# A change to a kernel

A Trainium2 kernel in raw Bass. Each change is traced through the code before it is run; then its result is given, and at the end why.

## The inputs

From the reference program:

~~~python
D_MODEL = 1024
BATCH = 1
SEQ = 512
DEPTH = 2
EPS = 1e-6
N_MEM = 256
HEAD_DIM = 64
X_HEADS = 4
X_WIDTH = X_HEADS * HEAD_DIM
MIX_WIDTH = D_MODEL
TM_WIDTH = MIX_WIDTH - X_WIDTH
LRU_WIDTH = TM_WIDTH
LRU_BLOCKS = 4
LRU_BLOCK = LRU_WIDTH // LRU_BLOCKS
CONV_WIDTH = 4
LRU_C = 8.0
LRU_IN = 2 * LRU_WIDTH + X_WIDTH
DSA_HEADS = TM_WIDTH // HEAD_DIM
DSA_V_DIM = 128
IDX_HEADS = 4
IDX_DIM = 64
TOPK_MAX = 256
Q_BLOCK = 128
DSA_SIZES = (DSA_HEADS * HEAD_DIM, HEAD_DIM, DSA_V_DIM, IDX_HEADS * IDX_DIM, IDX_DIM, IDX_HEADS, X_WIDTH)
DSA_IN = int(sum(DSA_SIZES))
DSA_SPLITS = tuple(int(c) for c in np.cumsum(DSA_SIZES)[:-1])
REL_BUCKETS = 32
REL_MAX_DIST = 128
N_GROUPS = 4
EXPERTS_PER_GROUP = 8
N_EXPERTS = N_GROUPS * EXPERTS_PER_GROUP
TOP_K_IN_GROUP = 2
D_EXPERT = 512
MOE_BLOCK = 128
N_LRU_LAYERS = (DEPTH + 1) // 2
N_DSA_LAYERS = DEPTH // 2
kernel_name = "hybrid_rglru_dsa_memxattn_hmoe"
~~~

The reference program's inputs, by name, type and shape:

~~~text
x: float32 [1, 512, 1024]
mem: float32 [1, 256, 1024]
norm_mix: float32 [2, 1024]
norm_ffn: float32 [2, 1024]
mem_norm: float32 [2, 1024]
w_mem_kv: float32 [2, 1024, 512]
xq_norm: float32 [2, 64]
xk_norm: float32 [2, 64]
w_out: float32 [2, 1024, 1024]
lru_w_in: float32 [1, 1024, 1792]
lru_conv_w: float32 [1, 4, 768]
lru_conv_b: float32 [1, 768]
lru_w_a: float32 [1, 4, 192, 192]
lru_b_a: float32 [1, 768]
lru_w_x: float32 [1, 4, 192, 192]
lru_b_x: float32 [1, 768]
lru_lambda: float32 [1, 768]
dsa_w_in: float32 [1, 1024, 1540]
dsa_q_norm: float32 [1, 64]
dsa_k_norm: float32 [1, 64]
dsa_w_uv: float32 [1, 12, 128, 64]
rel_bias: float32 [32, 12]
moe_w_group: float32 [2, 1024, 4]
moe_b_group: float32 [2, 4]
moe_w_router: float32 [2, 1024, 32]
moe_b_router: float32 [2, 32]
moe_w_gate: float32 [2, 32, 1024, 512]
moe_w_up: float32 [2, 32, 1024, 512]
moe_w_down: float32 [2, 32, 512, 1024]
~~~

## The kernel

This version passes the check below. Parts that the changes do not touch are left out, as marked.

~~~python
from contextlib import ExitStack
import numpy as np
import concourse.bass as bass
from concourse import mybir
F32 = mybir.dt.float32
BF16 = mybir.dt.bfloat16
I32 = mybir.dt.int32
U32 = mybir.dt.uint32
ALU = mybir.AluOpType
ACT = mybir.ActivationFunctionType
AX = mybir.AxisListType
P = 128
D = 1024
KD = D // P
S = 512
NT = S // P
M = 256
EPS = 1e-6
XH, HD = 4, 64
XW = XH * HD
LRU = D - XW
NC = LRU // P
LB = LRU // 4
CONV = 4
HEADS = LRU // HD
VD = 128
TOPK = min(256, S // 4)
W0 = 2 * LRU + XW
IH = 4
C_Q, C_K, C_V = 0, LRU, LRU + HD
C_QI = C_V + VD
C_KI = C_QI + IH * HD
C_WI = C_KI + HD
C_XQ = C_WI + IH
W1 = C_XQ + XW
NB, MAXD = 32, 128
NG, EG = 4, 8
NE = NG * EG
FE = 512
KF = FE // P
CAP = 64
NBLK = S // CAP
OVMAX = 2 * S // CAP
NS = 3
R = NG + NE
BIG = -1.0e30
TAKEN = -3.0e38
NOTOK = 4096.0
R_CW, R_CB, R_BA, R_BX, R_LAM = 0, CONV * NC, (CONV + 1) * NC, (CONV + 2) * NC, (CONV + 3) * NC
R_XQ = (CONV + 4) * NC
NPRM = R_XQ + 6
def bucket_onehot():
    d = S - 1 - np.arange(S + P, dtype=np.int64)
    d = np.maximum(d, 0)
    df = np.maximum(d, 1).astype(np.float32)
    half = NB // 2
    large = half + (np.log(df / np.float32(half)) / np.float32(np.log(MAXD / half)) * np.float32(NB - half)).astype(np.int32)
    b = np.where(d < half, d, np.minimum(large, NB - 1))
    return (np.arange(NB)[:, None] == b[None, :]).astype(np.float32)
class Jobs:
    def __init__(self):
        self.number, self.reader, self.before = {}, [], []
        self.count = {"act": 0, "dve": 0}
    def add(self, name, reader):
        self.number[name] = len(self.reader)
        self.reader.append(reader)
        self.count[reader] += 1
        self.before.append(dict(self.count))
    def emptied(self, name):
        n = self.number[name]
        return self.reader[n], self.before[n][self.reader[n]]
def attention_groups():
    return [(qb, g) for qb in range(NT) for g in range(HEADS // 4)]
def pt_reader(qb, g, s):
    return "act" if (s + g) % 2 else "dve"
def plan():
    j = Jobs()
    j.add("params", "act")
    j.add("bias0", "act")
    j.add("bias1", "act")
    for L in range(2):
# ... lines 82 to 86 left out
        for mt in range(2):
            j.add(f"{L}.memV.{mt}", "act")
        for t in range(NT):
            for h in range(2):
                j.add(f"{L}.xT.{t}.{h}", "dve")
        if L == 0:
            for name in ("sq.memK", "xq.0", "xq.1", "xs.0", "sq.xq.0", "xs.1", "sq.xq.1"):
                j.add(f"0.{name}", "act")
            for c in range(2, NC):
                j.add(f"0.xs.{c}", "act")
            for c in range(NC):
                j.add(f"0.gate.{c}", "act")
            for c in range(NC):
                j.add(f"0.ra.{c}", "act")
                j.add(f"0.rx.{c}", "act")
        else:
            j.add("1.sq.memK", "act")
            j.add("1.ki", "act")
            j.add("1.qi.0", "act")
            j.add("1.sq.ki", "act")
            j.add("1.qi.1", "act")
# ... lines 108 to 149 left out
def hybrid_trunk(nc, a, out):
    jobs = plan()
    scratch_bias = nc.dram_tensor("scratch_bias", (HEADS, S + P), F32).ap()
    scratch_rep = nc.dram_tensor("scratch_rep", (P, HEADS, S + P), F32).ap()
    scratch_xn = [nc.dram_tensor(f"scratch_xn{L}", (S, D), F32).ap() for L in range(2)]
    scratch_tab = [nc.dram_tensor(f"scratch_tab{L}", (S * NE, 2), F32).ap() for L in range(2)]
    scratch_ov = nc.dram_tensor("scratch_ov", (2, OVMAX, 2), I32)
    onehot_dram = nc.inline_tensor(bucket_onehot(), name="bucket_onehot")
    with ExitStack() as ctx:
        def sb(name, shape, dt=F32):
            return ctx.enter_context(nc.sbuf_tensor(name, shape, dt))
        def sem(name):
            return ctx.enter_context(nc.semaphore(name))
        SLOT = 3 * KD * FE
# ... lines 164 to 166 left out
        mix = sb("mix", [P, 8, S])
# ... lines 168 to 171 left out
        before = sb("before", [P, P], BF16)
# ... lines 173 to 182 left out
        prm = sb("prm", [P, NPRM])
        eps = sb("eps", [P, 1])
        gains = sb("gains", [P, 6, KD])
# ... lines 186 to 203 left out
        ps = ctx.enter_context(nc.psum_tensor("ps", [P, 8, 512], F32))
        def area(at, *shape, dt=F32):
            n = int(np.prod(shape))
            words = n if dt == F32 else n // 2
            v = arena[:, at:at + words]
            if dt != F32:
                v = v.bitcast(dt)
            if len(shape) == 1:
                return v
            names = "abcd"[:len(shape)]
            return v.rearrange(f"p ({' '.join(names)}) -> p {' '.join(names)}", **dict(zip(names[1:], shape[1:])))
        w_out = area(NS * SLOT - KD * D, KD, D)
        w_in = [area(NS * SLOT - KD * D - KD * W0, KD, W0), area(NS * SLOT - KD * D - KD * W1, KD, W1)]
# ... lines 217 to 219 left out
        mem = area(4096, 2, D)
        memT = area(6144, KD, M)
        xs = area(8192, NC, S + CONV - 1)
        gate_w = area(11284, 2, 2, 3, LB)
        xc = area(0, NC, S)
        xqT = [area(3072, 2, S), area(5120, 2, S)]
# ... lines 226 to 249 left out
        onehot = flatT[:, 512:768].bitcast(BF16)
# ... lines 251 to 254 left out
        hT = flatT[:, 2560:2816].rearrange("p (j n) -> p j n", j=KF)
        flatM = mix[:, :, :].rearrange("p a b -> p (a b)")
        xg = [flatM[0:CAP, s * D:(s + 1) * D] for s in range(NS)]
        y_rest = flatM[:, NS * D:NS * D + 512]
        HALF = [slice(0, CAP), slice(CAP, P)]
        route_area = flatT[:, 2816:4096]
        ld = {n: sem(f"ld_{n}") for n in ["mem", "x", "prm", "onehot", "gains", "broute", "wkv", "win", "wg",
                                          "wout", "wr", "bias", "wuv", "tab", "ovl"]}
        filled = sem("filled")
        emptied = {"act": sem("emptied_act"), "dve": sem("emptied_dve")}
        consts = sem("consts")
        act_line, dve_line, pool_line = sem("act_line"), sem("dve_line"), sem("pool_line")
        row_sums = sem("row_sums")
        rows_normed = sem("rows_normed")
        sq_ready = sem("sq_ready")
        feat_normed = sem("feat_normed")
        gain_ready = sem("gain_ready")
        xc_ready = sem("xc_ready")
        lru_tanh = sem("lru_tanh")
        lru_log = sem("lru_log")
        lru_exp = sem("lru_exp")
        lru_var = sem("lru_var")
        lru_root = sem("lru_root")
        lru_y = sem("lru_y")
        lru_par_a, lru_par_d = sem("lru_par_a"), sem("lru_par_d")
        dots_used = sem("dots_used")
        causal = sem("causal")
        masked = sem("masked")
        x_max = sem("x_max")
# ... lines 284 to 309 left out
        def wait_alone(eng, s, value):
            eng.wait_ge(s, value)
            eng.nop(nofuse=True)
        def wait_filled(eng, name):
            eng.wait_ge(filled, jobs.number[name] + 1)
        def wait_emptied(eng, name):
            who, n = jobs.emptied(name)
            eng.wait_ge(emptied[who], n)
        def bank(name):
            return ps[:, jobs.number[name] % 8, :]
        class Line:
            def __init__(self, eng, s):
                self.eng, self.s, self.n = eng, s, 0
            def step(self, ins):
                ins.then_inc(self.s, 1)
                self.n += 1
            def settle(self):
                self.eng.wait_ge(self.s, self.n)
            def link(self, ins):
                self.step(ins)
                self.settle()
        rows = {}
        for L in range(2):
# ... lines 333 to 338 left out
        def rs_view(key):
            return rsb[int(key[0])][:, feats[key] % 2, :]
        slot_base = [[0, 0, 0], [11, 11, 10]]
        block = ctx.enter_context(nc.Block())
        @block.sync
        def _(sp):
            sp.dma_start(x[:], a["x"][0].rearrange("(t p) d -> p t d", p=P)).then_inc(ld["x"], 16)
            def expert_weights(L, e, s, before_):
                wg, wu, wd = slots[s]
                if before_ is not None:
                    sp.wait_ge(m["gu_psum"], before_)
                sp.dma_start(wg, a["moe_w_gate"][L, bass.ds(e, 1)].rearrange("a (p k) n -> p (a k) n", k=KD)).then_inc(gu_landed[s], 16)
                sp.dma_start(wu, a["moe_w_up"][L, bass.ds(e, 1)].rearrange("a (p k) n -> p (a k) n", k=KD)).then_inc(gu_landed[s], 16)
                if before_ is not None:
                    sp.wait_ge(m["y_psum"], before_)
                sp.dma_start(wd, a["moe_w_down"][L, bass.ds(e, 1)].rearrange("a (p j) n -> p (a j) n", j=KF)).then_inc(d_landed[s], 16)
            for L in range(2):
                if L:
                    sp.wait_ge(moe_done, L)
                sp.dma_start(mem, a["mem"][0].rearrange("(t p) d -> p t d", p=P)).then_inc(ld["mem"], 16)
                sp.dma_start(w_kv, a["w_mem_kv"][L].rearrange("(p k) n -> p k n", k=KD)).then_inc(ld["wkv"], 16)
                w = a["lru_w_in"][0] if L == 0 else a["dsa_w_in"][0]
                sp.dma_start(w_in[L], w.rearrange("(p k) n -> p k n", k=KD)).then_inc(ld["win"], 16)
                if L == 0:
                    for g, src in enumerate((a["lru_w_a"][0], a["lru_w_x"][0])):
                        for pair in range(2):
                            even, odd = src[2 * pair], src[2 * pair + 1]
                            sp.dma_start(gate_w[:, g, pair, 0, :], even[0:128, :]).then_inc(ld["wg"], 16)
                            sp.dma_start(gate_w[0:64, g, pair, 1, :], even[128:LB, :]).then_inc(ld["wg"], 16)
                            sp.dma_start(gate_w[64:128, g, pair, 1, :], odd[0:64, :]).then_inc(ld["wg"], 16)
                            sp.dma_start(gate_w[:, g, pair, 2, :], odd[64:LB, :]).then_inc(ld["wg"], 16)
                else:
                    sp.wait_ge(bias_spread, 16)
# ... lines 372 to 407 left out
                with sp.If(n_ov > 0):
                    sp.wait_ge(m["y_psum"], NE * (L + 1))
                    with sp.Fori(0, n_ov) as i:
                        e = sp.value_load(ov_list[0:1, bass.ds(i * 2, 1)], min_val=0, max_val=NE - 1)
                        r = sp.value_load(ov_list[0:1, bass.ds(i * 2 + 1, 1)], min_val=0, max_val=(NBLK - 1) * CAP * NE + NE - 1)
                        wg, wu, wd = slots[0]
                        sp.dma_start(wg, a["moe_w_gate"][L, bass.ds(e, 1)].rearrange("a (p k) n -> p (a k) n", k=KD)).then_inc(o["landed"], 16)
                        sp.dma_start(wu, a["moe_w_up"][L, bass.ds(e, 1)].rearrange("a (p k) n -> p (a k) n", k=KD)).then_inc(o["landed"], 16)
                        sp.dma_start(wd, a["moe_w_down"][L, bass.ds(e, 1)].rearrange("a (p j) n -> p (a j) n", j=KF)).then_inc(o["landed"], 16)
# ... lines 417 to 427 left out
        def _(pool):
# ... lines 429 to 459 left out
            def scale_rows(buf, inv, n_heads, width):
                ins = None
                for h in range(n_heads):
                    ins = pool.tensor_scalar(buf[:, h, 0:width], buf[:, h, 0:width], inv[:, h:h + 1], 1.0, ALU.mult, ALU.mult)
                return ins
            def gather(L, e, s, n, first):
                if not first:
                    wait_alone(pool, m["xt_psum"], n - 2)
                pool.tensor_copy(idx[:, s:s + 1], tabS[0:CAP, e, 0:1] if isinstance(e, int) else
                                 tabS[0:CAP, bass.ds(e, 1), 0:1].rearrange("p a b -> p (a b)")).then_inc(idx_ready, 1)
                wait_alone(pool, idx_ready, n + 1)
                pool.indirect_dma_start(out=xg[s], out_offset=None, in_=scratch_xn[L],
                                        in_offset=bass.IndirectOffsetOnAxis(ap=idx[:, s:s + 1], axis=0),
                                        bounds_check=S - 1, oob_is_err=False).then_inc(gathered[s], 16)
            for L in range(2):
# ... lines 475 to 500 left out
                N = (NE + 1) * L
# ... lines 502 to 522 left out
        def _(act):
# ... lines 524 to 559 left out
            def row_norm(L, kind, n, src, junk, ready):
                for t in range(n):
                    ready(t)
                    k = rows[L, kind, t]
                    c = small[:, k % 8:k % 8 + 1]
                    if k > 8:
                        act.wait_ge(rows_normed, k - 8)
                    line.link(act.activation(junk(t), src(t), ACT.Square, accum_out=c))
                    act.activation(c, c, ACT.Sqrt, bias=eps[:, 0:1], scale=1.0 / D).then_inc(row_sums, 1)
            def raw(L, name, dst, width=512, square=True):
                wait_filled(act, f"{L}.{name}")
                act.activation(dst, bank(f"{L}.{name}")[:, 0:width], ACT.Copy).then_inc(emptied["act"], 1)
            def squares(key, dst, jobs_read):
                n = feats[key]
                if n > 2:
                    k2 = [f for f, v in feats.items() if v == n - 2][0]
                    wait_filled(act, k2[0] + ".sq" + k2[1:])
                for jn in jobs_read:
                    wait_emptied(act, jn)
                act.activation(sqb[int(key[0])][:, n % 2, :], dst, ACT.Square).then_inc(sq_ready, 1)
            def roots(key):
                n = feats[key]
                jn = key[0] + ".sq" + key[1:]
                wait_filled(act, jn)
                if n > 2:
                    act.wait_ge(feat_normed, n - 2)
                act.activation(rs_view(key), bank(jn), ACT.Sqrt, bias=eps[:, 0:1], scale=1.0 / HD).then_inc(emptied["act"], 1)
            for L in range(2):
                def mem_ready(t):
                    if t == 0:
                        act.wait_ge(ld["mem"], 16 * (L + 1))
                def x_ready(t):
                    if t == 0:
                        act.wait_ge(ld["x"], 16)
# ... lines 594 to 602 left out
                squares(f"{L}.memK", kraw, [f"{L}.memK.1"])
                roots(f"{L}.memK")
                if L == 0:
                    def conv_input(c):
                        wait_filled(act, f"0.xs.{c}")
                        act.activation(xs[:, c, CONV - 1:], bank(f"0.xs.{c}"), ACT.Copy).then_inc(emptied["act"], 1)
                    for c in range(2):
                        raw(0, f"xq.{c}", xqT[0][:, c, :])
                        squares(f"0.xq.{c}", xqT[0][:, c, :], [f"0.xq.{c}"])
                    for c in range(2):
                        conv_input(c)
                        roots(f"0.xq.{c}")
                    for c in range(2, NC):
                        conv_input(c)
                    for c in range(NC):
                        wait_filled(act, f"0.gate.{c}")
                        act.activation(mix[:, c, :], bank(f"0.gate.{c}"), ACT.Gelu_apprx_tanh).then_inc(emptied["act"], 1)
                    for c in range(NC):
                        b = lru[:, c % 2]
                        wait_filled(act, f"0.ra.{c}")
                        if c >= 2:
                            act.wait_ge(lru_y, c - 1)
                        if c == 0:
                            act.wait_ge(gain_ready, 1)
                            act.wait_ge(feat_normed, feats["0.xq.1"])
                        act.activation(b[:, 0, :], bank(f"0.ra.{c}"), ACT.Tanh, bias=small[:, 80 + c:81 + c], scale=0.5).then_inc(emptied["act"], 1)
                        wait_filled(act, f"0.rx.{c}")
                        act.activation(b[:, 2, :], bank(f"0.rx.{c}"), ACT.Tanh, bias=small[:, 86 + c:87 + c], scale=0.5).then_inc(emptied["act"], 1)
                        act.wait_ge(lru_log, c + 1)
                        act.activation(b[:, 1, :], b[:, 0, :], ACT.Tanh).then_inc(lru_tanh, 1)
                        act.wait_ge(lru_tanh, c + 1)
                        act.activation(b[:, 0, :], b[:, 0, :], ACT.Exp).then_inc(lru_exp, 1)
                        act.wait_ge(lru_var, c + 1)
                        act.activation(b[:, 1, :], b[:, 1, :], ACT.Sqrt).then_inc(lru_root, 1)
                else:
                    raw(1, "ki", kiT)
                    squares("1.ki", kiT, ["1.ki"])
                    raw(1, "qi.0", qiT[:, 0, :])
                    roots("1.ki")
                    raw(1, "qi.1", qiT[:, 1, :])
                    wait_filled(act, "1.v")
                    act.activation(v_sb[:, :, :], bank("1.v").rearrange("p (t n) -> p t n", t=NT), ACT.Copy).then_inc(emptied["act"], 1)
                    wait_filled(act, "1.wi")
                    act.activation(wi_sb[:, :, :], bank("1.wi")[:, 0:NT * IH].rearrange("p (t n) -> p t n", t=NT), ACT.Copy,
                                   scale=HD ** -0.5 * IH ** -0.5).then_inc(emptied["act"], 1)
                    for qb in range(1, NT):
                        n = (qb + 1) * P
                        for h in range(IH):
# ... lines 651 to 653 left out
                            if k >= 3:
                                act.wait_ge(dots_used, k - 2)
                            act.activation(relu[:, k % 3, 0:n], bank(jn)[:, 0:n], ACT.Relu).then_inc(emptied["act"], 1)
                    last = None
                    for name in ["k"] + [f"q.{c}" for c in range(NC)] + ["xq.0", "xq.1"]:
# ... lines 659 to 665 left out
                for t in range(NT + 1):
                    if t < NT:
# ... lines 668 to 671 left out
                        for h in range(XH):
# ... lines 673 to 676 left out
                            if h >= 2:
                                ins.then_inc(emptied["act"], 1)
                    if t:
                        jn = f"{L}.xp.{t - 1}.0"
                        wait_filled(act, jn)
                        if t >= 3:
                            wait_filled(act, f"{L}.xo.{t - 3}")
                        act.activation(PT_sb[L][:, (t - 1) % 2, 0, :], bank(jn), ACT.Copy).then_inc(emptied["act"], 1)
                if L == 1:
                    gs = attention_groups()
# ... lines 687 to 711 left out
                def split(q, n):
                    for h in range(2):
                        ins = act.activation(y_hm[h][HALF[h], :], ps[HALF[h], 3, :], ACT.Copy)
                        ins.then_inc(q["y_high"], 1)
                    for h in range(2):
                        act.wait_ge(q["y_rest"], n * 2 + (1 + h))
                        act.activation(y_hm[h][HALF[1 - h], :], y_rest[HALF[1 - h], :], ACT.Copy).then_inc(q["y_mid"], 1)
                def expert(n, first=False):
                    act.wait_ge(m["gu_psum"], n + 1)
                    act.activation(silu[CAP:2 * CAP, :], ps[0:CAP, 1, :], ACT.Silu).then_inc(m["silu_done"], 1)
                    act.wait_ge(m["ht_psum"], n + 1)
                    act.activation(hT, ps[:, 2, 0:KF * CAP].rearrange("p (j n) -> p j n", j=KF), ACT.Copy).then_inc(m["ht_sbuf"], 1)
                    act.wait_ge(m["y_psum"], n + 1)
                    if not first:
                        act.wait_ge(m["c_psum"], n * NT)
                    split(m, n)
# ... lines 728 to 743 left out
        def _(pe):
            state = {"n": 0}
            def open_bank(name):
                n = jobs.number[name]
                assert n == state["n"], (name, n, state)
                state["n"] += 1
                if n >= 8:
                    who = jobs.reader[n - 8]
                    pe.wait_ge(emptied[who], jobs.before[n - 8][who])
                return ps[:, n % 8, :]
            def product(name, pairs, cols=slice(0, 512), part=slice(0, P), close=True, b=None):
                b = open_bank(name) if b is None else b
                for i, (l, r) in enumerate(pairs):
                    ins = pe.matmul(b[part, cols], l, r, start=i == 0, stop=i == len(pairs) - 1)
                if close:
                    ins.then_inc(filled, 1)
                return b
            def transposes(name, src, parts=P, n=4, first=0, step=KD):
                b = open_bank(name)
                for k in range(n):
                    ins = pe.transpose(b[:, k * P:(k + 1) * P], src[:, first + k::step][:, 0:P], ident[:])
                ins.then_inc(filled, 1)
            def norm_sum(key):
                n = feats[key]
                pe.wait_ge(sq_ready, n)
                product(key[0] + ".sq" + key[1:], [(ones_head[:], sqb[int(key[0])][:, n % 2, :])])
            pe.wait_ge(consts, 1)
            pe.wait_ge(ld["prm"], 16 * 13)
            b = open_bank("params")
            pe.transpose(b[:, 0:NPRM], prm_rows[:, :], ident[0:NPRM, 0:NPRM]).then_inc(filled, 1)
            pe.wait_ge(ld["onehot"], 32)
            for h in range(2):
                product(f"bias{h}", [(flatT[0:NB, 2048:2048 + HEADS], flatT[0:NB, 1024 + h * 320:1024 + (h + 1) * 320])],
                        cols=slice(0, 320), part=slice(0, HEADS))
            for L in range(2):
                for mt in range(2):
                    pe.wait_ge(rows_normed, rows[L, "mem", mt])
                    for h in range(2):
                        transposes(f"{L}.memT.{mt}.{h}", mem[:, mt, :], first=4 * h)
                pe.wait_ge(ld["wkv"], 16 * (L + 1))
                wait_emptied(pe, f"{L}.memT.1.1")
                for c in range(2):
# ... lines 786 to 789 left out
                for t in range(NT):
                    pe.wait_ge(rows_normed, rows[L, "mix", t])
                    for h in range(2):
                        transposes(f"{L}.xT.{t}.{h}", xn[:, t, :], first=4 * h)
                norm_sum(f"{L}.memK")
                pe.wait_ge(ld["win"], 16 * (L + 1))
                wait_emptied(pe, f"{L}.xT.{NT - 1}.1")
                def project(name, c0, width=P):
                    product(f"{L}.{name}", [(w_in[L][:, k, c0:c0 + width], xT[:, k, :]) for k in range(KD)])
                def project_twice(name, c0):
                    b = open_bank(f"{L}.{name}")
                    for k in range(KD):
                        for h in range(2):
                            ins = pe.matmul(b[h * HD:(h + 1) * HD, :], w_in[L][:, k, c0:c0 + HD], xT[:, k, :],
                                            start=k == 0, stop=k == KD - 1)
                    ins.then_inc(filled, 1)
                if L == 0:
                    project("xq.0", 2 * LRU)
                    project("xq.1", 2 * LRU + P)
                    project("xs.0", 0)
                    norm_sum("0.xq.0")
                    project("xs.1", P)
                    norm_sum("0.xq.1")
                    for c in range(2, NC):
                        project(f"xs.{c}", c * P)
                    for c in range(NC):
                        project(f"gate.{c}", LRU + c * P)
                    pe.wait_ge(ld["wg"], 16 * 16)
                    for c in range(NC):
                        pair, r = c // 3, c % 3
                        for g, nm in ((0, "ra"), (1, "rx")):
                            w = gate_w[:, g, pair]
                            x0, x1, x2 = (xc[:, 3 * pair + q, :] for q in range(3))
                            pe.wait_ge(xc_ready, 3 * pair + (2 if r == 0 else 3))
                            b = open_bank(f"0.{nm}.{c}")
                            if r == 0:
# ... lines 826 to 832 left out
                                    terms = [(w[:, 0, cols], x0), (w[0:64, 1, cols], x1[0:64])]
                                else:
                                    terms = [(w[64:P, 1, cols], x1[64:P]), (w[:, 2, cols], x2)]
                                for i, (l, rr) in enumerate(terms):
                                    ins = pe.matmul(b[part, :], l, rr, start=i == 0, stop=i == 1)
                            ins.then_inc(filled, 1)
                else:
                    project_twice("ki", C_KI)
                    project("qi.0", C_QI)
                    norm_sum("1.ki")
                    project("qi.1", C_QI + P)
                    for nm, c0, w in (("v", C_V, VD), ("wi", C_WI, IH)):
                        b = open_bank(f"1.{nm}")
# ... lines 846 to 867 left out
                for t in range(NT + 1):
                    if t < NT:
                        if t == 0:
                            pe.wait_ge(feat_normed, feats[f"{L}.xq.1"])
                        bs = [open_bank(f"{L}.xl.{t}.{par}") for par in range(2)]
                        for h in range(XH):
# ... lines 874 to 970 left out
                def tokens_T(src, s_):
                    for k in range(KD):
                        ins = pe.transpose(ps[:, 0, k * CAP:(k + 1) * CAP], src[:, k::KD][:, 0:P], ident[0:CAP, 0:CAP])
                    ins.then_inc(s_, 1)
                def gate_up(slot, s_):
                    wg, wu, _ = slots[slot]
                    for k in range(KD):
                        pe.matmul(ps[0:CAP, 1, :], tokT[:, k, :], wg[:, k, :], start=k == 0, stop=k == KD - 1)
                        ins = pe.matmul(ps[CAP:P, 1, :], tokT[:, k, :], wu[:, k, :], start=k == 0, stop=k == KD - 1)
                    ins.then_inc(s_, 1)
                def hidden_T(s_):
                    for j in range(KF):
                        ins = pe.transpose(ps[:, 2, j * CAP:(j + 1) * CAP], h_sb[0:CAP, j::KF][:, 0:P], ident[0:CAP, 0:CAP])
                    ins.then_inc(s_, 1)
                def down(slot, s_):
                    wd = slots[slot][2]
                    for j in range(KF):
                        pe.matmul(ps[0:CAP, 3, :], hT[:, j, :], wd[:, j, 0:512], start=j == 0, stop=j == KF - 1)
                        ins = pe.matmul(ps[CAP:P, 3, :], hT[:, j, :], wd[:, j, 512:D], start=j == 0, stop=j == KF - 1)
                    ins.then_inc(s_, 1)
                def combine(t, s_):
                    for h in range(2):
                        b = ps[:, 4 + 2 * (t % 2) + h, :]
                        lo = HALF[1 - h]
                        pe.matmul(b, onehot[:, t * P:(t + 1) * P], y_hm[h], start=True, stop=False)
                        ins = pe.matmul(b, onehot[lo, t * P:(t + 1) * P], y_lo[lo, :], start=False, stop=True)
                    ins.then_inc(s_, 1)
                def combine_of(n, ts, started=True):
                    for t in ts:
                        if t == 0:
                            pe.wait_ge(m["y_mid"], n * 2 + 2)
                            pe.wait_ge(m["y_low"], n * 2 + 2)
                            pe.wait_ge(m["g_done"], n + 1)
                        if started or t >= 2:
                            pe.wait_ge(m["c_added"], n * NT + (t - 1))
                        combine(t, m["c_psum"])
# ... lines 1007 to 1059 left out
        def _(dve):
            line = Line(dve, dve_line)
            def rows_normalise(L, kind, n, src, dst, ready=lambda t: None):
                for t in range(n):
                    k = rows[L, kind, t]
                    c = small[:, k % 8:k % 8 + 1]
                    r = small[:, 8 + k % 8:9 + k % 8]
                    dve.wait_ge(row_sums, k)
                    ready(t)
                    line.link(dve.reciprocal(r, c))
                    dve.tensor_scalar(dst(t), src(t), r, None, ALU.mult).then_inc(rows_normed, 1)
                    dve.wait_ge(rows_normed, k)
            def features_normalise(key, dst, gain):
                n = feats[key]
                wait_emptied(dve, key[0] + ".sq" + key[1:])
                r = rs_view(key)
                line.link(dve.reciprocal(r, r))
                dve.scalar_tensor_tensor(out=dst, in0=dst, scalar=gain, in1=r, op0=ALU.mult, op1=ALU.mult).then_inc(feat_normed, 1)
            def spread_gain(name, dst, g, h, width):
                wait_filled(dve, name)
                dve.tensor_tensor(dst, bank(name).rearrange("p (k n) -> p k n", k=4)[:, :, 0:width],
                                  gains[:, g, 4 * h:4 * h + 4].unsqueeze(2).to_broadcast([P, 4, width]), ALU.mult)\
                   .then_inc(emptied["dve"], 1)
            wait_emptied(dve, "params")
            lam = prm[:, R_LAM:R_LAM + NC]
# ... lines 1085 to 1110 left out
            dve.wait_ge(gain_ready, 1)
            dve.wait_ge(ld["gains"], 96)
            dve.wait_ge(ld["broute"], 64)
            for L in range(2):
                rows_normalise(L, "mem", 2, lambda t: mem[:, t, :], lambda t: mem[:, t, :])
# ... lines 1116 to 1121 left out
                        spread_gain(f"{L}.memT.{mt}.{h}", memT[:, 4 * h:4 * h + 4, mt * P:(mt + 1) * P], 3 * L, h, P)
                for t in range(NT):
                    for h in range(2):
                        spread_gain(f"{L}.xT.{t}.{h}", xT[:, 4 * h:4 * h + 4, t * P:(t + 1) * P], 3 * L + 1, h, P)
                features_normalise(f"{L}.memK", memKT[:, :, :].rearrange("p a b -> p (a b)"), small[:, 152 + L:153 + L])
                if L == 0:
                    for c in range(NC):
                        wait_emptied(dve, f"0.xs.{c}")
                        line.link(dve.tensor_scalar(xc[:, c, :], xs[:, c, 0:S], prm[:, R_CW + c:R_CW + c + 1],
                                                    prm[:, R_CB + c:R_CB + c + 1], ALU.mult, ALU.add))
                        for k in range(1, CONV):
                            r = R_CW + k * NC + c
                            ins = dve.scalar_tensor_tensor(out=xc[:, c, :], in0=xs[:, c, k:k + S], scalar=prm[:, r:r + 1],
                                                           in1=xc[:, c, :], op0=ALU.mult, op1=ALU.add)
                            if k < CONV - 1:
                                line.link(ins)
                            else:
                                ins.then_inc(xc_ready, 1)
                    dve.wait_ge(xc_ready, NC)
                    for c in range(2):
                        features_normalise(f"0.xq.{c}", xqT[0][:, c, :], one)
                    def recurrence(c):
                        b = lru[:, c % 2]
                        wait_emptied(dve, f"0.rx.{c}")
                        dve.tensor_scalar(b[:, 0, :], b[:, 0, :], 1.0, small[:, 144 + c:145 + c], ALU.add, ALU.mult).then_inc(lru_log, 1)
                        line.step(dve.scalar_tensor_tensor(out=b[:, 2, :], in0=b[:, 2, :], scalar=1.0, in1=xc[:, c, :],
                                                           op0=ALU.add, op1=ALU.mult))
                        dve.wait_ge(lru_tanh, c + 1)
                        d = xs[:, c, 0:S]
                        line.link(dve.tensor_scalar(d, b[:, 1, :], -1.0, 1.0, ALU.mult, ALU.add))
                        line.link(dve.reciprocal(d, d))
                        dve.scalar_tensor_tensor(out=b[:, 1, :], in0=b[:, 1, :], scalar=-2.0, in1=d, op0=ALU.mult, op1=ALU.mult)\
                           .then_inc(lru_var, 1)
                        dve.wait_ge(lru_root, c + 1)
                        line.link(dve.scalar_tensor_tensor(out=b[:, 1, :], in0=b[:, 1, :], scalar=0.5, in1=b[:, 2, :],
                                                           op0=ALU.mult, op1=ALU.mult))
                        dve.wait_ge(lru_exp, c + 1)
                        line.link(dve.tensor_tensor_scan(d, b[:, 0, :], b[:, 1, :], 0.0, ALU.mult, ALU.add))
                        wait_emptied(dve, f"0.gate.{c}")
                        dve.tensor_tensor(mix[:, c, :], mix[:, c, :], d, ALU.mult).then_inc(lru_y, 1)
                    for c in range(NC):
                        recurrence(c)
                else:
                    features_normalise("1.ki", kiT, one)
                    def scores(qb):
                        n = (qb + 1) * P
                        for h in range(IH):
                            k = (qb - 1) * IH + h
                            wait_emptied(dve, f"1.dot.{qb}.{h}")
                            if h == 0:
                                dve.tensor_scalar(score[qb][:, 0:n], relu[:, k % 3, 0:n], wi_sb[:, qb, 0:1], None, ALU.mult).then_inc(dots_used, 1)
                            else:
                                dve.wait_ge(dots_used, k)
                                dve.scalar_tensor_tensor(out=score[qb][:, 0:n], in0=relu[:, k % 3, 0:n], scalar=wi_sb[:, qb, h:h + 1],
                                                         in1=score[qb][:, 0:n], op0=ALU.mult, op1=ALU.add).then_inc(dots_used, 1)
                    def take_largest(qb):
                        n = (qb + 1) * P
                        dve.wait_ge(causal, qb if qb == 1 else qb + 1)
                        for r in range(TOPK // 8):
                            line.link(dve.max(small[:, 200:208], score[qb][:, 0:n]))
                            line.link(dve.match_replace(score[qb][:, 0:n], small[:, 200:208], score[qb][:, 0:n], TAKEN))
                        dve.tensor_scalar(masks[qb][:, 0:n], score[qb][:, 0:n], TAKEN / 1.5, BIG, ALU.is_gt, ALU.mult).then_inc(masked, 1)
# ... lines 1184 to 1196 left out
                for t in range(NT + 1):
                    if t < NT:
# ... lines 1199 to 1208 left out
                        if t >= 2:
                            dve.wait_ge(x_prob, L * NT + t - 1)
                        dve.reciprocal(small[:, 32 + q4:36 + q4], small[:, 24 + q4:28 + q4]).then_inc(x_inv, 1)
                    if t:
                        tt = t - 1
# ... lines 1214 to 1337 left out
                NO = (NBLK - 1) * NE
# ... lines 1339 to 1352 left out
                def tokens_out(s_psum, val, s_sbuf):
                    dve.wait_ge(s_psum, val)
                    dve.tensor_tensor(tokT, ps[:, 0, :].rearrange("p (k n) -> p k n", k=KD),
                                      gains[:, 3 * L + 2, :].unsqueeze(2).to_broadcast([P, KD, CAP]), ALU.mult).then_inc(s_sbuf, 1)
                def hidden(c, s_):
                    dve.scalar_tensor_tensor(out=h_sb[0:CAP, :], in0=ps[CAP:P, 1, :], scalar=c[CAP:P, 1:2], in1=silu[CAP:P, :],
                                             op0=ALU.mult, op1=ALU.mult).then_inc(s_, 1)
                def one_hot(c, s_):
                    dve.tensor_scalar(onehot, iota_tok[:], c[:, 0:1], None, ALU.is_equal).then_inc(s_, 1)
                def split(q, n):
                    for h in range(2):
                        dve.wait_ge(q["y_high"], n * 2 + (1 + h))
                        dve.tensor_tensor(y_rest[HALF[1 - h], :], ps[HALF[h], 3, :], y_hm[h][HALF[h], :], ALU.subtract)\
                           .then_inc(q["y_rest"], 1)
                    for h in range(2):
                        dve.wait_ge(q["y_mid"], n * 2 + (1 + h))
                        o_ = HALF[1 - h]
                        dve.tensor_tensor(y_lo[o_, :], y_rest[o_, :], y_hm[h][o_, :], ALU.subtract).then_inc(q["y_low"], 1)
                def add_tile(t, s_):
                    b = 4 + 2 * (t % 2)
                    dve.tensor_tensor(x[:, t, :], ps[:, b:b + 2, :].rearrange("p a n -> p (a n)"), x[:, t, :], ALU.add).then_inc(s_, 1)
                def add_of(n, ts, started=True):
                    for t in ts:
                        dve.wait_ge(m["c_psum"], n * NT + (t + 1))
                        if started:
                            dve.wait_ge(m["c_added"], n * NT + (t - 3))
                        add_tile(t, m["c_added"])
# ... lines 1380 to 1419 left out
_INS = ["x", "mem", "norm_mix", "norm_ffn", "mem_norm", "w_mem_kv", "xq_norm", "xk_norm", "w_out", "lru_w_in", "lru_conv_w",
# ... lines 1421 to 1423 left out
def kernel(**inputs):
# ... lines 1425 to 1428 left out
    for name in _INS:
        v = np.ascontiguousarray(inputs[name])
        arrays[f"in_{name}"] = v
        aps[name] = nc.dram_tensor(f"in_{name}", v.shape, mybir.dt.from_np(v.dtype), kind="ExternalInput").ap()
    out = nc.dram_tensor("out", (1, S, D), F32, kind="ExternalOutput").ap()
# ... lines 1434 to 1437 left out
~~~

## The check

Each version is built for the chip and then run in the instruction-level simulator with its race detector on. The run must end, and the outputs must be finite and agree with the reference within bounds. A version can fail by a data race, a semaphore race, a deadlock, NaN or inf, wrong values, a read of memory that it has not written, or a refusal by the build. The simulator fills memory that was never written with NaN and refuses most reads of bytes that still belong to an earlier tile. The race detector takes semaphore waits and drains, with what follows from them, as order. Queue order serves between TensorE's matmuls and transposes, except in the row-tile case below; on another engine it does not order a compute instruction's write after an earlier compute instruction's read, whatever the distance. It also counts as data races, when nothing orders them, two engines on one PSUM bank and 32-partition quadrant, reads included; two matmuls from different row tiles of one tiling mode into one bank and quadrant; and two Pool instructions in which different Q7 cores both read or both write the same 16 partitions, the cores being counted from each operand's start partition. A wait on an engine's compute instruction covers its earlier compute instructions. Most reads of SBUF or PSUM bytes last written under another tensor's name are refused, padding included.

## Change 1, to the kernel above

~~~diff
--- before.py
+++ after.py
@@ -69,6 +69,11 @@
     def emptied(self, name):
         n = self.number[name]
         return self.reader[n], self.before[n][self.reader[n]]
+def lru_order():
+    steps = [("conv", c) for c in range(3)]
+    for c in range(NC):
+        steps += [("rec", c), ("conv", c + 3) if c < 3 else ("gate", c - 3)]
+    return steps + [("gate", c) for c in range(NC - 3, NC)]
 def attention_groups():
     return [(qb, g) for qb in range(NT) for g in range(HEADS // 4)]
 def pt_reader(qb, g, s):
@@ -90,15 +95,18 @@
             for h in range(2):
                 j.add(f"{L}.xT.{t}.{h}", "dve")
         if L == 0:
-            for name in ("sq.memK", "xq.0", "xq.1", "xs.0", "sq.xq.0", "xs.1", "sq.xq.1"):
-                j.add(f"0.{name}", "act")
-            for c in range(2, NC):
-                j.add(f"0.xs.{c}", "act")
-            for c in range(NC):
-                j.add(f"0.gate.{c}", "act")
-            for c in range(NC):
-                j.add(f"0.ra.{c}", "act")
-                j.add(f"0.rx.{c}", "act")
+            j.add("0.sq.memK", "act")
+            for what, c in lru_order():
+                if what == "rec":
+                    j.add(f"0.ra.{c}", "act")
+                    j.add(f"0.rx.{c}", "act")
+                elif what == "gate":
+                    j.add(f"0.gate.{c}", "act")
+                else:
+                    j.add(f"0.xs.{c}", "act")
+                    if c == 2:
+                        for name in ("xq.0", "xq.1", "sq.xq.0", "sq.xq.1"):
+                            j.add(f"0.{name}", "act")
         else:
             j.add("1.sq.memK", "act")
             j.add("1.ki", "act")
@@ -258,7 +266,7 @@
         y_rest = flatM[:, NS * D:NS * D + 512]
         HALF = [slice(0, CAP), slice(CAP, P)]
         route_area = flatT[:, 2816:4096]
-        ld = {n: sem(f"ld_{n}") for n in ["mem", "x", "prm", "onehot", "gains", "broute", "wkv", "win", "wg",
+        ld = {n: sem(f"ld_{n}") for n in ["mem", "x", "prm", "onehot", "gains", "broute", "wkv", "win", "winq", "wing", "wg",
                                           "wout", "wr", "bias", "wuv", "tab", "ovl"]}
         filled = sem("filled")
         emptied = {"act": sem("emptied_act"), "dve": sem("emptied_dve")}
@@ -273,7 +281,9 @@
         lru_tanh = sem("lru_tanh")
         lru_log = sem("lru_log")
         lru_exp = sem("lru_exp")
+        lru_sq = sem("lru_sq")
         lru_var = sem("lru_var")
+        lru_h = sem("lru_h")
         lru_root = sem("lru_root")
         lru_y = sem("lru_y")
         lru_par_a, lru_par_d = sem("lru_par_a"), sem("lru_par_d")
@@ -342,7 +352,6 @@
         block = ctx.enter_context(nc.Block())
         @block.sync
         def _(sp):
-            sp.dma_start(x[:], a["x"][0].rearrange("(t p) d -> p t d", p=P)).then_inc(ld["x"], 16)
             def expert_weights(L, e, s, before_):
                 wg, wu, wd = slots[s]
                 if before_ is not None:
@@ -358,7 +367,13 @@
                 sp.dma_start(mem, a["mem"][0].rearrange("(t p) d -> p t d", p=P)).then_inc(ld["mem"], 16)
                 sp.dma_start(w_kv, a["w_mem_kv"][L].rearrange("(p k) n -> p k n", k=KD)).then_inc(ld["wkv"], 16)
                 w = a["lru_w_in"][0] if L == 0 else a["dsa_w_in"][0]
-                sp.dma_start(w_in[L], w.rearrange("(p k) n -> p k n", k=KD)).then_inc(ld["win"], 16)
+                w = w.rearrange("(p k) n -> p k n", k=KD)
+                if L == 0:
+                    sp.dma_start(x[:], a["x"][0].rearrange("(t p) d -> p t d", p=P)).then_inc(ld["x"], 16)
+                    for n, c0, c1 in (("win", 0, LRU), ("winq", 2 * LRU, W0), ("wing", LRU, 2 * LRU)):
+                        sp.dma_start(w_in[0][:, :, c0:c1], w[:, :, c0:c1]).then_inc(ld[n], 16)
+                else:
+                    sp.dma_start(w_in[1], w).then_inc(ld["win"], 16)
                 if L == 0:
                     for g, src in enumerate((a["lru_w_a"][0], a["lru_w_x"][0])):
                         for pair in range(2):
@@ -606,22 +621,11 @@
                     def conv_input(c):
                         wait_filled(act, f"0.xs.{c}")
                         act.activation(xs[:, c, CONV - 1:], bank(f"0.xs.{c}"), ACT.Copy).then_inc(emptied["act"], 1)
-                    for c in range(2):
-                        raw(0, f"xq.{c}", xqT[0][:, c, :])
-                        squares(f"0.xq.{c}", xqT[0][:, c, :], [f"0.xq.{c}"])
-                    for c in range(2):
-                        conv_input(c)
-                        roots(f"0.xq.{c}")
-                    for c in range(2, NC):
-                        conv_input(c)
-                    for c in range(NC):
-                        wait_filled(act, f"0.gate.{c}")
-                        act.activation(mix[:, c, :], bank(f"0.gate.{c}"), ACT.Gelu_apprx_tanh).then_inc(emptied["act"], 1)
-                    for c in range(NC):
+                    def recurrence(c):
                         b = lru[:, c % 2]
                         wait_filled(act, f"0.ra.{c}")
                         if c >= 2:
-                            act.wait_ge(lru_y, c - 1)
+                            act.wait_ge(lru_h, c - 1)
                         if c == 0:
                             act.wait_ge(gain_ready, 1)
                             act.wait_ge(feat_normed, feats["0.xq.1"])
@@ -632,8 +636,24 @@
                         act.activation(b[:, 1, :], b[:, 0, :], ACT.Tanh).then_inc(lru_tanh, 1)
                         act.wait_ge(lru_tanh, c + 1)
                         act.activation(b[:, 0, :], b[:, 0, :], ACT.Exp).then_inc(lru_exp, 1)
+                        act.wait_ge(lru_exp, c + 1)
+                        act.activation(xs[:, c, 0:S], b[:, 0, :], ACT.Square).then_inc(lru_sq, 1)
                         act.wait_ge(lru_var, c + 1)
-                        act.activation(b[:, 1, :], b[:, 1, :], ACT.Sqrt).then_inc(lru_root, 1)
+                        act.activation(b[:, 1, :], b[:, 1, :], ACT.Sqrt, scale=-1.0).then_inc(lru_root, 1)
+                    for what, c in lru_order():
+                        if what == "rec":
+                            recurrence(c)
+                        elif what == "gate":
+                            wait_filled(act, f"0.gate.{c}")
+                            act.activation(mix[:, c, :], bank(f"0.gate.{c}"), ACT.Gelu_apprx_tanh).then_inc(emptied["act"], 1)
+                        else:
+                            conv_input(c)
+                            if c == 2:
+                                for q in range(2):
+                                    raw(0, f"xq.{q}", xqT[0][:, q, :])
+                                    squares(f"0.xq.{q}", xqT[0][:, q, :], [f"0.xq.{q}"])
+                                for q in range(2):
+                                    roots(f"0.xq.{q}")
                 else:
                     raw(1, "ki", kiT)
                     squares("1.ki", kiT, ["1.ki"])
@@ -804,18 +824,9 @@
                                             start=k == 0, stop=k == KD - 1)
                     ins.then_inc(filled, 1)
                 if L == 0:
-                    project("xq.0", 2 * LRU)
-                    project("xq.1", 2 * LRU + P)
-                    project("xs.0", 0)
-                    norm_sum("0.xq.0")
-                    project("xs.1", P)
-                    norm_sum("0.xq.1")
-                    for c in range(2, NC):
-                        project(f"xs.{c}", c * P)
-                    for c in range(NC):
-                        project(f"gate.{c}", LRU + c * P)
-                    pe.wait_ge(ld["wg"], 16 * 16)
-                    for c in range(NC):
+                    def block_gates(c):
+                        if c == 0:
+                            pe.wait_ge(ld["wg"], 16 * 16)
                         pair, r = c // 3, c % 3
                         for g, nm in ((0, "ra"), (1, "rx")):
                             w = gate_w[:, g, pair]
@@ -836,6 +847,21 @@
                                 for i, (l, rr) in enumerate(terms):
                                     ins = pe.matmul(b[part, :], l, rr, start=i == 0, stop=i == 1)
                             ins.then_inc(filled, 1)
+                    for what, c in lru_order():
+                        if what == "rec":
+                            block_gates(c)
+                        elif what == "gate":
+                            if c == 0:
+                                pe.wait_ge(ld["wing"], 16)
+                            project(f"gate.{c}", LRU + c * P)
+                        else:
+                            project(f"xs.{c}", c * P)
+                            if c == 2:
+                                pe.wait_ge(ld["winq"], 16)
+                                project("xq.0", 2 * LRU)
+                                project("xq.1", 2 * LRU + P)
+                                norm_sum("0.xq.0")
+                                norm_sum("0.xq.1")
                 else:
                     project_twice("ki", C_KI)
                     project("qi.0", C_QI)
@@ -1125,7 +1151,7 @@
                         spread_gain(f"{L}.xT.{t}.{h}", xT[:, 4 * h:4 * h + 4, t * P:(t + 1) * P], 3 * L + 1, h, P)
                 features_normalise(f"{L}.memK", memKT[:, :, :].rearrange("p a b -> p (a b)"), small[:, 152 + L:153 + L])
                 if L == 0:
-                    for c in range(NC):
+                    def convolve(c):
                         wait_emptied(dve, f"0.xs.{c}")
                         line.link(dve.tensor_scalar(xc[:, c, :], xs[:, c, 0:S], prm[:, R_CW + c:R_CW + c + 1],
                                                     prm[:, R_CB + c:R_CB + c + 1], ALU.mult, ALU.add))
@@ -1137,30 +1163,33 @@
                                 line.link(ins)
                             else:
                                 ins.then_inc(xc_ready, 1)
-                    dve.wait_ge(xc_ready, NC)
-                    for c in range(2):
-                        features_normalise(f"0.xq.{c}", xqT[0][:, c, :], one)
                     def recurrence(c):
                         b = lru[:, c % 2]
                         wait_emptied(dve, f"0.rx.{c}")
                         dve.tensor_scalar(b[:, 0, :], b[:, 0, :], 1.0, small[:, 144 + c:145 + c], ALU.add, ALU.mult).then_inc(lru_log, 1)
+                        dve.wait_ge(xc_ready, c + 1)
                         line.step(dve.scalar_tensor_tensor(out=b[:, 2, :], in0=b[:, 2, :], scalar=1.0, in1=xc[:, c, :],
                                                            op0=ALU.add, op1=ALU.mult))
-                        dve.wait_ge(lru_tanh, c + 1)
+                        dve.wait_ge(lru_sq, c + 1)
                         d = xs[:, c, 0:S]
-                        line.link(dve.tensor_scalar(d, b[:, 1, :], -1.0, 1.0, ALU.mult, ALU.add))
-                        line.link(dve.reciprocal(d, d))
-                        dve.scalar_tensor_tensor(out=b[:, 1, :], in0=b[:, 1, :], scalar=-2.0, in1=d, op0=ALU.mult, op1=ALU.mult)\
+                        dve.scalar_tensor_tensor(out=b[:, 1, :], in0=d, scalar=1.0, in1=b[:, 1, :], op0=ALU.add, op1=ALU.mult)\
                            .then_inc(lru_var, 1)
                         dve.wait_ge(lru_root, c + 1)
                         line.link(dve.scalar_tensor_tensor(out=b[:, 1, :], in0=b[:, 1, :], scalar=0.5, in1=b[:, 2, :],
                                                            op0=ALU.mult, op1=ALU.mult))
-                        dve.wait_ge(lru_exp, c + 1)
-                        line.link(dve.tensor_tensor_scan(d, b[:, 0, :], b[:, 1, :], 0.0, ALU.mult, ALU.add))
+                        dve.tensor_tensor_scan(d, b[:, 0, :], b[:, 1, :], 0.0, ALU.mult, ALU.add).then_inc(lru_h, 1)
+                    for what, c in lru_order():
+                        if what == "conv":
+                            convolve(c)
+                            if c == 2:
+                                for q in range(2):
+                                    features_normalise(f"0.xq.{q}", xqT[0][:, q, :], one)
+                        elif what == "rec":
+                            recurrence(c)
+                    for c in range(NC):
+                        dve.wait_ge(lru_h, c + 1)
                         wait_emptied(dve, f"0.gate.{c}")
-                        dve.tensor_tensor(mix[:, c, :], mix[:, c, :], d, ALU.mult).then_inc(lru_y, 1)
-                    for c in range(NC):
-                        recurrence(c)
+                        dve.tensor_tensor(mix[:, c, :], mix[:, c, :], xs[:, c, 0:S], ALU.mult).then_inc(lru_y, 1)
                 else:
                     features_normalise("1.ki", kiT, one)
                     def scores(qb):
~~~

### Trace

1. The diff in order.
- `lru_order()`: new host list of conv, rec and gate steps.
- `plan()`: layer 0 job numbers permuted, so PSUM banks `n % 8` move.
- `ld`: adds `winq` and `wing`. `lru_sq` and `lru_h` are added.
- sync: the `x` load moves after `mem` and `w_kv`; `w_in[0]` is loaded in three column parts.
- act: convolution inputs, xq, recurrence and gates are interleaved. A Square into `xs[:, c, 0:S]` is new, Sqrt takes `scale=-1.0`, and the reuse wait becomes `lru_h`.
- pe: same interleave, with waits on `winq` and `wing`.
- dve: `convolve(c)`, a shorter `recurrence(c)`, and the gate product moved to a last loop.

2. `NC` = 768/128 = 6. The list is conv 0, 1, 2; rec0, conv3; rec1, conv4; rec2, conv5; rec3, gate0; rec4, gate1; rec5, gate2; gate3, 4, 5. Every conv, rec and gate appears once, six each.

3. Do job numbers agree with the PE order? Counting `0.sq.memK` as 0: xs.0-2 = 1-3, xq.0/1 = 4/5, sq.xq.0/1 = 6/7, ra.0/rx.0 = 8/9, xs.3 = 10, ra.1/rx.1 = 11/12, xs.4 = 13, ra.2/rx.2 = 14/15, xs.5 = 16, ra.3/rx.3 = 17/18, gate.0 = 19, ra.4/rx.4 = 20/21, gate.1 = 22, ra.5/rx.5 = 23/24, gate.2-5 = 25-28. PE issues xs.2, then both xq projections, then both `norm_sum` calls: the same. The `assert n == state["n"]` holds. The total of jobs is unchanged at 29, all read by act, so later numbers do not shift.

4. Does act empty them in that order, as `jobs.before` needs? After `conv_input(2)` come raw xq.0, raw xq.1 (squares between, which do not count), roots 0 and roots 1: 3, 4, 5, 6, 7. Each rec empties ra then rx. Bank reuse: ra.0 (8) waits for sq.memK, ra.3 (17) for rx.0 (9), gate.0 (19) for ra.1 (11), gate.5 (28) for ra.4 (20). All are emptied by earlier act steps.

5. Can the three engines lock? Rec0 on PE waits `xc_ready` 2, and dve has run conv 0-2 without needing a rec. Act rec0 waits `feat_normed` for xq.1; dve does both normalisations right after conv 2, and PE has issued sq.xq.1 before ra.0. Ra.1 needs `xc_ready` 3. Ra.3 needs 3+2 = 5, given by conv4, which dve runs after rec1; ra.4 needs 6, from conv5 after rec2. Act does `conv_input(3)` after its rec0 part, and dve convolves 3 after its rec0 part. Gates 0-5 on act need only PE and `wing`. The waits point backwards in one shared order, so no cycle shows.

6. Feature buffers: memK, xq.0 and xq.1 rotate over two slots. Their numbering is in unprinted lines, but their relative order is unchanged: Square for xq.1 waits for sq.memK filled and its root waits for `feat_normed` of memK. Dve normalised memK before any conv. Closed by `act.wait_ge(feat_normed, n - 2)`.

7. The new Square overwrites the convolution's source. Is dve done reading `xs[:, c, k:k+S]`? Act passed `act.wait_ge(lru_log, c + 1)`, and the incrementing dve instruction follows all of conv c, also for c = 3 (conv3 is between rec0 and rec1). The wait covers earlier dve instructions, so the write is ordered after those reads. The old data came from `conv_input(c)`, ordered through `emptied`. Closed.

8. Inside rec c. Exp writes b0; `act.wait_ge(lru_exp, c + 1)` precedes Square reading it. Dve waits `lru_sq`, covering Square and the earlier Tanh write of b1, although the dve wait on `lru_tanh` is gone. Dve writes b1, increments `lru_var`; act waits, Sqrt writes b1, increments `lru_root`; dve waits.

9. The removed links also settled the `line.step` write of b2. Is the read of b2 in the 0.5 product now unordered on dve? The later var instruction increments `lru_var`; act waits on it, which covers the b2 write, and dve then waits `lru_root`, which follows that wait. The chain orders write before read. The same chain orders the scan's write of `d` after the var instruction's read. The removed dve wait on `lru_exp` is covered too, since Sqrt follows Exp on act. `line.link` settles b1 before the scan.

10. Does double buffering hold when the wait changes from `lru_y` to `lru_h`? At c = 2 act waits `lru_h` 1, incremented by scan 0, the last reader of b0 and b1; the b2 reader was linked before it. At c = 5 the wait is 4: scan 3. Act's own reads of b0 and b1 are ordered by `lru_sq` and `lru_root` through dve. Closed by the scan's `.then_inc(lru_h, 1)`.

11. Values. With a = exp(l), tanh(l) = (a²-1)/(a²+1), so (a²+1)·tanh(l) = a²-1. Sqrt with scale -1 gives sqrt(1-a²). The old form -2t/(1-t) also equals 1-a². The (a²+1) factor is positive and t is not, given a negative log decay as the old square root also required; no negative argument appears. Cancellation is no worse.

12. The dve `xc_ready` block wait is gone. Its readers are PE, with own waits, and the b2 instruction, now after `dve.wait_ge(xc_ready, c + 1)`. The last loop waits `lru_h` c+1 and `emptied` of gate.c before multiplying; `lru_y` still reaches 6. No later conv or rec touches another c's `xs` row, so the held states survive.

13. DMA parts: columns 0:768, 1536:1792 and 768:1536 cover W0 = 1792. PE waits `win` 16 before xs, `winq` before xq, `wing` before gate.0. In layer 1 `win` reaches 32, the value `16 * (L + 1)` asks for. The `x` load is still awaited by `ld["x"]`. Each run is a contiguous last dim in HBM, and each semaphore serves one transfer in layer 0.

14. Memory layout: `xs` ends at 8192+3090 = 11282, `gate_w` at 13588, and `w_in[0]` spans 14336-28672. What is now live longer is `xT` and `w_in[0]`, up to gate.5, while `lru` is written already in rec0. The placement of `lru`, and the sync waits guarding expert slots over `w_in`, are in unprinted lines. If `lru` shared bytes with `xT`, or a slot load waited on rx.5 alone, this order would break. No printed line shows either; the act wait on `feat_normed` before the first `lru` write still stands.

15. Legality: Square, Sqrt with immediate scale, and a dve operation with two SBUF inputs both from partition 0 are ordinary. Two added loads, each with its own semaphore, and the semaphores `lru_sq` and `lru_h` are a small growth.

16. No fault follows from the printed lines. The riskiest new access is Square into `xs[:, c, 0:S]`, closed by `act.wait_ge(lru_log, c + 1)`; next is the b2 read, closed through `lru_var` and `lru_root`. The remaining doubt is the hidden aliasing of step 14, which would show as a data race or wrong values. The forecast is a pass.

Verdict before the run: it passes the check (chance of passing: 75 in 100).

### Result

The version passed the check.

## Why change 1 passed

A near version deadlocked:

~~~text
DeadlockException: Deadlock detected!
simulate(): machine quiescent with 73 timeline(s) still parked — deadlock:
  core 0 I-1836: parked on SemWait { wait: SyncWait { sync_type: semaphore, id: 118, ant_name: Some("emptied_act"), wait_mode: sem_ge_imm, wait_value: Some(16), wait_reg: None }, receive_overhead_ns: 29 }
  core 0 I-4501: parked on SemWait { wait: SyncWait { sync_type: semaphore, id: 118, ant_name: Some("emptied_act"), wait_mode: sem_ge_imm, wait_value: Some(17), wait_reg: None }, receive_overhead_ns: 7 }
[cut]
~~~

From that version to this one:

~~~diff
--- before.py
+++ after.py
@@ -1181,8 +1181,8 @@
                     for what, c in lru_order():
                         if what == "conv":
-                            if c == 3:
+                            convolve(c)
+                            if c == 2:
                                 for q in range(2):
                                     features_normalise(f"0.xq.{q}", xqT[0][:, q, :], one)
-                            convolve(c)
                         elif what == "rec":
                             recurrence(c)
~~~

The easiest place to break was the start of rec0, where three engines meet. Act does `act.wait_ge(feat_normed, feats["0.xq.1"])` before its first Tanh, which empties ra.0. Dve's rec0 begins with `wait_emptied(dve, f"0.rx.{c}")`. So dve must normalise both xq features before rec0. `if c == 2:` after `convolve(c)` does that, since `lru_order()` puts conv 2 before rec0.

The near version normalised under `if c == 3:`, and conv3 follows rec0. Dve then waited for rx.0 while act waited for dve's normalisation.

The message fits. Counting sq.memK as layer job 0, rx.0 is job 9. With seven act jobs before sq.memK (likely params, bias0, bias1, two memK, two memV, partly left out), rx.0 needs `emptied_act` 17: dve's wait. The value 16 is ra.0, job 8, whose bank PE wants for xs.5, job 16. Likely I-4501 is dve and I-1836 PE; the act wait is in the cut part. The code decides the case: each engine runs its stream in order, and the waits form a cycle.

On a chip. No chip run of this version is shown, and a pass in the simulator leaves that open.

The trace in hindsight. Step 5 decided it: "dve does both normalisations right after conv 2" is exactly the placement that the near version lacks. Steps 3 and 4 supply the job order, and their counts hold: 29 jobs, ra.3 as 17 reusing 9, gate.5 as 28 reusing 20. Steps 7 to 10 close the data-order risks by printed waits. Step 14 rested on left-out lines for the placement of `lru` and the slot waits; the pass settles that doubt for the simulator only. Step 6 leaned on unprinted feature numbering, settled likewise.

To carry over. When per-chunk stages are interleaved across engines that wait on each other, walk each engine's stream up to its first cross-engine wait and check that one-time work, such as a normalisation, is issued before the stage in which the consumer's wait blocks the producer.
